# A change to a kernel

A Trainium2 kernel in Tile. Each change is traced through the code before it is run; then its result is given, and at the end why.

## The inputs

From the reference program:

~~~python
D_MODEL = 1024
BATCH = 1
SEQ = 256
DEPTH = 1
CHUNK = 64
Q_BLOCK = 128
MEM_LEN = 256
MEM_HEADS = 4
MEM_DIM = D_MODEL // MEM_HEADS
FOX_DIM = 64
FOX_W = D_MODEL // 4
FOX_HEADS = FOX_W // FOX_DIM
DIFF_QK_DIM = 32
DIFF_V_DIM = 2 * DIFF_QK_DIM
DIFF_W = D_MODEL // 4
DIFF_HEADS = DIFF_W // DIFF_V_DIM
HGRN_DIM = 128
HGRN_W = D_MODEL - FOX_W - DIFF_W
HGRN_HEADS = HGRN_W // HGRN_DIM
MIX_W = FOX_W + DIFF_W + HGRN_W
IN_SIZES = (FOX_W, FOX_W, FOX_W, FOX_HEADS, DIFF_W, DIFF_W, DIFF_W, HGRN_W, HGRN_W, HGRN_W, HGRN_W)
IN_W = sum(IN_SIZES)
N_EXPERTS = 16
N_GROUPS = 4
EXPERTS_PER_GROUP = N_EXPERTS // N_GROUPS
TOP_K = 2
EXPERT_FF = D_MODEL // 2
ALPHA = (2 * DEPTH) ** 0.25
BETA = (8 * DEPTH) ** -0.25
LN_EPS = 1e-5
kernel_name = 'hybrid_fox_diff_hgrn2_moe_encoder'
_drawn_inputs = setup_inputs
def setup_inputs(seed: int = 0) -> dict:
    key = jax.random.key(seed)
    ks = jax.random.split(key, 26)
    f32 = jnp.float32
    def nrm(k, shape, scale):
        return jax.random.normal(k, shape, f32) * scale
    d = D_MODEL
    return {
        'x': nrm(ks[0], (BATCH, SEQ, d), 1.0),
        'mem': nrm(ks[1], (BATCH, MEM_LEN, d), 1.0),
        'ln_in_g': 1.0 + nrm(ks[2], (d,), 0.02),
        'ln_in_b': nrm(ks[3], (d,), 0.02),
        'w_in': nrm(ks[4], (DEPTH, d, IN_W), d ** -0.5),
        'fox_fb': jax.random.uniform(ks[5], (DEPTH, FOX_HEADS), f32, 1.0, 3.0),
        'lam_q1': nrm(ks[6], (DEPTH, DIFF_QK_DIM), 0.1),
        'lam_k1': nrm(ks[7], (DEPTH, DIFF_QK_DIM), 0.1),
        'lam_q2': nrm(ks[8], (DEPTH, DIFF_QK_DIM), 0.1),
        'lam_k2': nrm(ks[9], (DEPTH, DIFF_QK_DIM), 0.1),
        'diff_norm_g': 1.0 + nrm(ks[10], (DEPTH, DIFF_V_DIM), 0.02),
        'hgrn_lb': nrm(ks[11], (DEPTH, HGRN_W), 0.1),
        'hgrn_norm_g': 1.0 + nrm(ks[12], (DEPTH, HGRN_DIM), 0.02),
        'w_out': nrm(ks[13], (DEPTH, MIX_W, d), BETA * MIX_W ** -0.5),
        'mem_wq': nrm(ks[14], (DEPTH, d, d), d ** -0.5),
        'mem_wk': nrm(ks[15], (DEPTH, d, d), d ** -0.5),
        'mem_wv': nrm(ks[16], (DEPTH, d, d), d ** -0.5),
        'mem_wo': nrm(ks[17], (DEPTH, d, d), BETA * d ** -0.5),
        'router_w': nrm(ks[18], (d, N_EXPERTS), d ** -0.5),
        'router_b': nrm(ks[19], (N_EXPERTS,), 0.01),
        'w1': nrm(ks[20], (DEPTH, N_EXPERTS, d, EXPERT_FF), d ** -0.5),
        'w3': nrm(ks[21], (DEPTH, N_EXPERTS, d, EXPERT_FF), d ** -0.5),
        'w2': nrm(ks[22], (DEPTH, N_EXPERTS, EXPERT_FF, d), BETA * EXPERT_FF ** -0.5),
        'ln_g': 1.0 + nrm(ks[23], (DEPTH, 3, d), 0.02),
        'ln_b': nrm(ks[24], (DEPTH, 3, d), 0.02),
    }
def setup_inputs(seed=0):
    import zlib
    import numpy as np
    out = dict(_drawn_inputs(seed))
    spreads = {}
    factors = {'lam_q1': 2.692,
     'lam_k1': 2.687,
     'lam_k2': 8.0,
     'diff_norm_g': 3.487,
     'hgrn_norm_g': 3.507}
    for name, (base, spread) in spreads.items():
        noise = np.random.default_rng([zlib.crc32(name.encode()), seed]).standard_normal(out[name].shape)
        drawn = base * np.exp(spread * noise) if base else spread * noise
        out[name] = jnp.asarray(drawn.astype(out[name].dtype))
    for name, factor in factors.items():
        out[name] = (out[name] * factor).astype(out[name].dtype)
    return out
~~~

## The kernel

This version passes the check below. Parts that the changes do not touch are left out, as marked.

~~~python
import math
from contextlib import ExitStack
import concourse.bass as bass
import concourse.tile as tile
from concourse import mybir
from concourse.masks import make_identity
from concourse._compat import with_exitstack
F32 = mybir.dt.float32
F32R = mybir.dt.float32r
BF = mybir.dt.bfloat16
I32 = mybir.dt.int32
AF = mybir.ActivationFunctionType
OP = mybir.AluOpType
AX = mybir.AxisListType
PSUM = bass.MemoryType.PSUM
P = 128
T = 256
D = 1024
KT = 8
NE = 16
FF = 512
CAP = 64
ALPHA = 2.0 ** 0.25
IALPHA = 1.0 / ALPHA
EPS = 1e-5
LAM_INIT = 0.2
NEG = -1e30
SLOT = 8 * 260
@with_exitstack
def encoder_kernel(
    ctx: ExitStack,
    tc: tile.TileContext,
    x, mem, ln_in_g, ln_in_b, w_in, fox_fb, lam_q1, lam_k1, lam_q2, lam_k2,
    diff_norm_g, hgrn_norm_g, w_out, mem_wq, mem_wk, mem_wv, mem_wo,
    router_w, router_b, w1, w3, w2, ln_g, ln_b,
    out,
    dbg=None,
):
    nc = tc.nc
    V, S, G, TE = nc.vector, nc.scalar, nc.gpsimd, nc.tensor
    def tap(name, ap):
        if dbg is not None and name in dbg:
            nc.sync.dma_start(dbg[name], ap)
    x, mem, w_in, w_out = x[0], mem[0], w_in[0], w_out[0]
    mem_wq, mem_wk, mem_wv, mem_wo = mem_wq[0], mem_wk[0], mem_wv[0], mem_wo[0]
    w1, w3, w2 = w1[0], w3[0], w2[0]
    out = out[0]
    man_ctx = ExitStack()
    man_ctx.enter_context(tc.manual_schedule())
    const = ctx.enter_context(tc.tile_pool(name="const", bufs=1))
    small = ctx.enter_context(tc.tile_pool(name="small", bufs=6))
    keep = ctx.enter_context(tc.tile_pool(name="keep", bufs=1))
    ringa = ctx.enter_context(tc.tile_pool(name="ringa", bufs=1))
    ps_ctx = ExitStack()
    pp_ = ps_ctx.enter_context(tc.tile_pool(name="pp", bufs=1, space=PSUM))
    pools = [None]
    ws = ctx.enter_context(tc.tile_pool(name="ws", bufs=1))
    xa_ctx = ExitStack()
    xa = xa_ctx.enter_context(tc.tile_pool(name="xa", bufs=1))
    mix_ctx = ExitStack()
    mix = mix_ctx.enter_context(tc.tile_pool(name="mix", bufs=1, side="right"))
    NA, NB_, NC_ = 3, 7, 6
    cnt = [0]
    class Ring:
        def __init__(self, slots):
            self.slots, self.pos = slots, 0
        def next(self, n=SLOT):
            pool, tag, bufs = self.slots[self.pos % len(self.slots)]
            self.pos += 1
            cnt[0] += 1
            return pool.tile([P, n], F32, tag=tag, name=f"w_{cnt[0]}", bufs=bufs)
    class Slots:
        def __init__(self, pool, tag, n, shape, dt=F32):
            self.pool, self.shape, self.dt = pool, shape, dt
            self.free = [f"{tag}{i}" for i in range(n)]
            self.held = {}
        def get(self, name):
            if not self.free:
                return None
            tag = self.free.pop(0)
            cnt[0] += 1
            t = self.pool.tile(self.shape, self.dt, tag=tag, name=f"{name}_{cnt[0]}", bufs=1)
            self.held[id(t)] = (tag, t)
            return t
        def need(self, name):
            while True:
                t = self.get(name)
                if t is not None:
                    return t
                yield "wait"
        def put(self, t):
            self.free.append(self.held.pop(id(t))[0])
    b1 = Slots(pp_, "b1", 2, [P, 512])
    b2 = Slots(pp_, "b2", 2, [P, 1024])
    bj = Slots(pp_, "bj", 2, [P, 512])
    x4 = Slots(mix, "x4", 2, [P, 1024])
    ring = Ring([(ringa, f"wa{i}", 1) for i in range(NA)])
    def t8(tag, dt=F32):
        cnt[0] += 1
        return xa.tile([P, KT, T], dt, tag=f"t8{tag}", name=f"t8{tag}_{cnt[0]}", bufs=1)
    def sm(shape, name, dt=F32):
        cnt[0] += 1
        return small.tile(shape, dt, tag=f"sm_{'_'.join(map(str, shape))}_{dt}", name=f"{name}_{cnt[0]}")
    def ps1(name):
        cnt[0] += 1
        return pools[0].tile([P, 512], F32, tag="p1", name=f"{name}_{cnt[0]}")
    xz = keep.tile([P, 2, D], F32, tag="xz", name="xz")
    mt = t8("A").rearrange("p k t -> p (k t)").rearrange("p (b c) -> p b c", b=2)
    for tb in range(2):
        nc.sync.dma_start(mt[:, tb, :], mem[tb * P:(tb + 1) * P, :])
    rows0 = []
    for i, a in enumerate((ln_in_g, ln_in_b)):
        rows0.append(x4.get(f"row{i}"))
        S.dma_start(rows0[i][0:1, :], a.unsqueeze(0))
    def load_w(src, c0, n, parts=1):
        t = ring.next()
        tv = t[:, :KT * n].rearrange("p (k n) -> p k n", k=KT)
        sv = src[:, c0:c0 + n].rearrange("(k p) n -> p k n", p=P)
        for i in range(parts):
            k = slice(i * KT // parts, (i + 1) * KT // parts)
            nc.sync.dma_start(tv[:, k, :], sv[:, k, :])
        return t, n
    S.preload_act_table_set("natural_log_exp_and_others")
    ident = const.tile([P, P], F32, tag="ident", name="ident")
    make_identity(nc, ident)
    gb0 = ws.tile([P, 2, D], F32, tag="act", name="gb0", bufs=2)
# ... lines 127 to 129 left out
    identb = const.tile([P, P], BF, tag="identb", name="identb")
    make_identity(nc, identb)
    epsc = const.tile([P, 2], F32, tag="epsc", name="epsc")
    G.memset(epsc[:, 0:1], EPS)
    G.memset(epsc[:, 1:2], EPS * IALPHA * IALPHA)
    rowU = mix.tile([P, 2, P], F32, tag="rowU", name="rowU")
    G.memset(rowU, 1.0)
    G.affine_select(out=rowU[:, 0, :], in_=rowU[:, 0, :], compare_op=OP.is_ge, fill=0.0,
                    base=0, pattern=[[1, P]], channel_multiplier=-1)
    rowG = mix.tile([P, 2, P], F32, tag="rowG", name="rowG")
# ... lines 140 to 142 left out
    foxm = mix.tile([P, 2, 2, P], BF, tag="foxm", name="foxm")
# ... lines 144 to 147 left out
    dfm = mix.tile([P, 3, P], BF, tag="dfm", name="dfm")
# ... lines 149 to 151 left out
    LEVELS = [128, 64, 32, 16, 8, 4, 2]
    lmask = {}
    for B in LEVELS[2:]:
        h = B // 2
        m = mix.tile([P, P // B, h], BF, tag=f"lm{B}", name=f"lm{B}")
# ... lines 157 to 162 left out
    ones_seg = mix.tile([P, 8, 64], BF, tag="ones_seg", name="ones_seg")
    G.memset(ones_seg, 1.0)
    G.memset(ones_seg[:, :, 0:1], 0.0)
    strict = const.tile([P, 2, P], BF, tag="strict", name="strict")
# ... lines 167 to 169 left out
    iota1 = const.tile([P, CAP], F32, tag="iota1", name="iota1")
    G.iota(iota1, pattern=[[1, CAP]], base=1, channel_multiplier=0,
           allow_small_or_imprecise_dtypes=True)
    grp16 = const.tile([P, NE], F32, tag="grp16", name="grp16")
    G.iota(grp16, pattern=[[1, 4], [0, 4]], base=0, channel_multiplier=0,
           allow_small_or_imprecise_dtypes=True)
    iota16 = const.tile([P, NE], F32, tag="iota16", name="iota16")
    G.iota(iota16, pattern=[[1, NE]], base=0, channel_multiplier=0,
           allow_small_or_imprecise_dtypes=True)
    def load_gb(ln, t):
        gb = t.rearrange("p (a d) -> p a d", a=2)
        for i, a in enumerate((ln_g, ln_b)):
            nc.sync.dma_start(gb[:, i, :], a[0, ln:ln + 1, :].to_broadcast([P, D]))
        return gb
    def rsqrt(dst, v, eps_ap, eps, n, beside=None):
        l = sm([P, n], "rs_l")
        S.activation(l, v, AF.Ln, bias=eps_ap)
        S.activation(dst, l, AF.Exp, scale=-0.5)
        if beside:
            beside()
        a = sm([P, n], "rs_a")
        V.scalar_tensor_tensor(a, v, eps, dst, op0=OP.add, op1=OP.mult)
        V.tensor_mul(a, a, dst)
        V.tensor_scalar(a, a, -0.5, 1.5, op0=OP.mult, op1=OP.add)
        V.tensor_mul(dst, dst, a)
    def ln_rows(dst, z, st, gb, eps_i, eps, then=None):
        mv = sm([P, 2], "mv")
        V.bn_aggr(mv, st)
        r = sm([P, 1], "rstd")
        def first(half):
            c = slice(512 * half, 512 * half + 512)
            zc = z[half] if isinstance(z, list) else z[:, c]
            V.scalar_tensor_tensor(dst[:, c], zc, mv[:, 0:1], gb[:, 0, c], op0=OP.subtract, op1=OP.mult)
# ... lines 203 to 211 left out
    def do_split(full, a):
        hi, lo = a
        S.copy(hi, full)
        V.tensor_sub(lo, full, hi.bitcast(F32))
    def to_T(src, tb, a=None, full=None):
        c0, c1 = tb * P, (tb + 1) * P
        pss = []
# ... lines 219 to 225 left out
        for half, ps in enumerate(pss):
# ... lines 227 to 236 left out
    def split_w(j, half):
        t, n = j.w
        if half == 0:
            cnt[0] += 1
            j.ws = tuple(ws.tile([P, SLOT], F32R, tag=tag, name=f"{tag}_{cnt[0]}", bufs=2) for tag in ("wh", "wl"))
        sl = slice(half * 4 * n, (half + 1) * 4 * n)
        S.copy(j.ws[0][:, sl], t[:, sl])
        V.tensor_sub(j.ws[1][:, sl], t[:, sl], j.ws[0][:, sl].bitcast(F32))
    def parts(j):
        return tuple(a[:, :KT * j.n].rearrange("p (k n) -> p k n", k=KT) for a in j.ws)
    def proj_a(o, w, cb, a):
        wh, wl = w
        ah, al = a
        c = slice(cb * P, (cb + 1) * P)
        for kt in range(KT):
            TE.matmul(o, wh[:, kt, c], ah[:, kt, :], start=(kt == 0), stop=False)
            TE.matmul(o, wh[:, kt, c], al[:, kt, :], start=False, stop=False)
        for kt in range(KT):
            TE.matmul(o, wl[:, kt, c], ah[:, kt, :], start=False, stop=(kt == KT - 1))
    def proj_b(o, w, tb, a, part=range(KT), first=True, last=True):
        wh, wl = w
        ah, al = a
        c = slice(tb * P, (tb + 1) * P)
        for n, kt in enumerate(part):
            TE.matmul(o, ah[:, kt, c], wh[:, kt, :], start=(first and n == 0), stop=False)
            TE.matmul(o, al[:, kt, c], wh[:, kt, :], start=False, stop=False)
        for n, kt in enumerate(part):
            TE.matmul(o, ah[:, kt, c], wl[:, kt, :], start=False, stop=(last and n == len(part) - 1))
    LOGEXP, SILU = "natural_log_exp_and_others", "silu_and_others"
    def preload(name):
        x = S.preload_act_table_set(name)
        if pools[0]:
            tc.keep_in_program_order(x)
    def act(dt=F32R):
        cnt[0] += 1
        return ws.tile([P, KT, T], dt, tag="act", name=f"act_{cnt[0]}", bufs=2)
    class Job:
        def __init__(self, name, src, c0, n, half, after=None):
            self.name, self.src, self.c0, self.n, self.half, self.after = name, src, c0, n, half, after
    WAIT = "wait"
    jobs, done, active = [], set(), []
    n_load, n_split, n_run = [0], [0], [0]
    AHEAD = NA
    def loads_ahead(n):
        while n_load[0] < min(n, len(jobs)):
            j = jobs[n_load[0]]
            j.w = load_w(j.src, j.c0, j.n, parts=2 if n_load[0] == 0 else 1)
            n_load[0] += 1
    def splits_ahead(n):
        while n_split[0] < min(n, 2 * len(jobs)):
            split_w(jobs[n_split[0] // 2], n_split[0] % 2)
            n_split[0] += 1
    def start(*gens):
        active.extend(gens)
    def tick():
        todo = list(active)
        while todo:
            blocked, moved = [], False
            for g in todo:
                n = len(active)
                try:
                    if next(g) == WAIT:
                        blocked.append(g)
                    else:
                        moved = True
                except StopIteration:
                    active.remove(g)
                    moved = True
                    n -= 1
                blocked += active[n:]
            todo = blocked if moved else []
    def run(n=1, extra=None, first=False):
        for _ in range(n):
            i = n_run[0]
            j = jobs[i]
            for half in range(2):
                loads_ahead(i + 1 + AHEAD)
                splits_ahead(2 * i + 2)
                if not first:
                    splits_ahead(2 * i + 3 + half)
                j.half(j, half)
                tick()
                splits_ahead(2 * i + 3 + half)
            if j.after:
                j.after(j)
            if extra:
                extra()
            done.add(j.name)
            n_run[0] += 1
    def drain():
        while active:
            tick()
    def begin(g):
        next(g)
        start(g)
    def finish(g):
        for _ in g:
            pass
    def until(*names):
        while not all(n in done for n in names):
            yield WAIT
    def rows2(t):
        return t.rearrange("p k t -> p (k t)").rearrange("p (b c) -> p b c", b=2)
    def job_a(name, src, c0, a, evac):
        def half(j, cb):
            if cb == 0:
                j.ps = bj.get(name)
            proj_a(j.ps[:, cb * T:(cb + 1) * T], parts(j), cb, a)
        def after(j):
            evac(j.ps.rearrange("p (a t) -> p a t", a=2))
            bj.put(j.ps)
        jobs.append(Job(name, src, c0, 256, half, after))
    def job_b(name, src, c0, a, evac):
        def half(j, tb):
            if tb == 0:
                j.ps = bj.get(name)
            proj_b(j.ps[:, tb * 256:(tb + 1) * 256], parts(j), tb, a)
        def after(j):
            evac(j.ps.rearrange("p (a t) -> p a t", a=2))
            bj.put(j.ps)
        jobs.append(Job(name, src, c0, 256, half, after))
    def to(op, dst):
        return lambda ps: op(dst, ps)
    def silu(dst, src):
        S.activation(dst, src, AF.Silu)
    hT = t8("B", F32R), t8("C", F32R)
    memT = t8("D", F32R), t8("E", F32R)
    kT = t8("F")
    hc = mix.tile([P, 4, T], F32, tag="hc", name="hc")
    fq = mix.tile([P, 2, T], F32, tag="fq", name="fq")
    fk = mix.tile([P, 2, T], F32, tag="fk", name="fk")
    fv = mix.tile([P, 2, 256], F32, tag="fv", name="fv")
    dq = mix.tile([P, 2, T], F32, tag="dq", name="dq")
    dk = mix.tile([P, 2, T], F32, tag="dk", name="dk")
    dv = mix.tile([P, 2, 256], F32, tag="dv", name="dv")
    lf = const.tile([P, 2, 4], F32, tag="lf", name="lf")
    h = keep.tile([P, 2, D], F32, tag="h", name="h")
    blk1 = mix.tile([P, P], F32, tag="blk1", name="blk1")
# ... lines 375 to 378 left out
    def hq(): return hold["hqk"][:, 0:4, :]
    def hk(): return hold["hqk"][:, 4:8, :]
    def hv(): return rows2(hold["hvg"][:, 0:4, :])
    def hgs(): return rows2(hold["hvg"][:, 4:8, :])
    def bc(ap, n):
        return ap.to_broadcast(list(ap.shape[:-1]) + [n])
    def hf_chain(i, ps):
# ... lines 386 to 394 left out
        V.scalar_tensor_tensor(l, psv, 0.0, e, op0=OP.min, op1=OP.subtract)
        V.scalar_tensor_tensor(k, psv, -1.0, l, op0=OP.mult, op1=OP.add)
        b1.put(ps)
        S.activation(k, k, AF.Exp)
        V.tensor_tensor_scan(hc[:, 2 * i:2 * i + 2, :].rearrange("p a t -> p (a t)"),
                             ones_seg.rearrange("p a b -> p (a b)"),
                             l.rearrange("p a t -> p (a t)"), 0.0, op0=OP.mult, op1=OP.add)
        x4.put(t)
        done.add(f"hc{i}")
    def job_hf(i):
        def half(j, cb):
            if cb == 0:
                j.ps = b1.get("hf")
            proj_a(j.ps[:, cb * T:(cb + 1) * T], parts(j), cb, hT)
        def after(j):
            if i == 0:
                preload(LOGEXP)
            start(hf_chain(i, j.ps))
        jobs.append(Job(f"hf{i}", w_in, 2052 + 256 * i, 256, half, after))
    def job_fv():
        def half(j, tb):
            ps = bj.get("fv")
            proj_b(ps[:, :260], parts(j), tb, hT)
            j.pss = ([] if tb == 0 else j.pss) + [ps]
        def after(j):
            for tb, ps in enumerate(j.pss):
                V.tensor_add(lf[:, tb, :], ps[:, 256:260], fb)
                V.tensor_copy(fv[:, tb, :], ps[:, :256])
                bj.put(ps)
            fe = sm([P, 2, 4], "fe")
            S.activation(fe, lf, AF.Abs)
            S.activation(fe, fe, AF.Exp, scale=-1.0)
            S.activation(fe, fe, AF.Ln, bias=1.0)
            V.scalar_tensor_tensor(lf, lf, 0.0, fe, op0=OP.min, op1=OP.subtract)
        jobs.append(Job("fv", w_in, 512, 260, half, after))
    def job_hi(i):
        job_b(f"hi{i}", w_in, 2564 + 256 * i, hT,
              lambda ps: V.tensor_copy(hv()[:, :, 256 * i:256 * i + 256], ps))
    def job_hg(i):
        def half(j, tb):
            if tb == 0:
                j.ps = bj.get("hg")
            proj_b(j.ps[:, tb * 256:(tb + 1) * 256], parts(j), tb, hT)
        jobs.append(Job(f"hg{i}", w_in, 3076 + 256 * i, 256, half, lambda j: begin(hg_chain(i, j.ps))))
    def hg_chain(i, ps):
        e = hgs()[:, :, 256 * i:256 * i + 256]
        psv = ps.rearrange("p (a t) -> p a t", a=2)
        S.activation(e, psv, AF.Abs)
        S.activation(e, e, AF.Exp, scale=-1.0)
        S.activation(e, e, AF.Ln, bias=1.0)
        yield
        V.scalar_tensor_tensor(e, psv, 0.0, e, op0=OP.min, op1=OP.subtract)
        S.activation(e, e, AF.Exp)
        yield
        V.tensor_mul(e, e, psv)
        bj.put(ps)
    def job_hq(i):
        job_a(f"hq{i}", w_in, 1540 + 256 * i, hT, lambda ps: silu(hq()[:, 2 * i:2 * i + 2, :], ps))
    def job_mv(i):
        def evac(ps):
            if "mv" not in hold:
                hold["mv"] = rows2(t8("A"))
            V.tensor_copy(hold["mv"][:, :, 256 * i:256 * i + 256], ps)
        job_b(f"mv{i}", mem_wv, 256 * i, memT, evac)
    def job_mk(i):
        job_a(f"mk{i}", mem_wk, 256 * i, memT, to(S.copy, kT[:, 2 * i:2 * i + 2, :]))
    def job_mq(i):
        def evac(ps):
            if "qT" not in hold:
                hold["qT"] = t8("B")
            S.copy(hold["qT"][:, 2 * i:2 * i + 2, :], ps)
        job_a(f"mq{i}", mem_wq, 256 * i, h1T, evac)
    sts = {}
    def res_mm(ln, j, i, tb, a):
        proj_b(j.ps[:, :256], parts(j), tb, a)
    def res_out(ln, j, i, tb):
        c = slice(256 * i, 256 * i + 256)
        if (ln, tb) not in sts:
            sts[ln, tb] = const.tile([P, 4, 6], F32, tag=f"st{ln}{tb}", name=f"st{ln}{tb}")
        V.scalar_tensor_tensor(xz[:, tb, c], j.ps[:, :256], IALPHA, h[:, tb, c],
                               op0=OP.mult, op1=OP.add)
        V.bn_stats(sts[ln, tb][:, i, :], xz[:, tb, c])
    def job_res(ln, wsrc, i, a):
        def half(j, tb):
            if tb == 1:
                res_out(ln, j, i, 0)
                bj.put(j.ps)
            j.ps = bj.get(f"z{i}")
            res_mm(ln, j, i, tb, a)
        def after(j):
            res_out(ln, j, i, 1)
            bj.put(j.ps)
        jobs.append(Job(f"z{ln}{i}", wsrc, 256 * i, 256, half, after))
    yTs, h1T, at = [], [], []
    ORDER = ("mk0 mk1 mk2 hq0 hq1 hf0 hf1 dq dk dv fv fq fk hg0 hi0 hg1 hi1 mk3 mv0 "
             "wo0 wo1 wo2 wo3 mv1 mv2 mq0 mq1 mq2 mq3 mv3 mo0 mo1 mo2 mo3").split()
    makers = {"mk": job_mk, "mv": job_mv, "mq": job_mq, "hq": job_hq, "hg": job_hg, "hf": job_hf, "hi": job_hi,
              "wo": lambda i: job_res(0, w_out, i, yTs), "mo": lambda i: job_res(1, mem_wo, i, at)}
    for name in ORDER:
        if name == "fv":
            job_fv()
        elif name in ("dq", "dk", "fq", "fk"):
            c0 = {"dq": 772, "dk": 1028, "fq": 0, "fk": 256}[name]
            job_a(name, w_in, c0, hT, to(S.copy, {"dq": dq, "dk": dk, "fq": fq, "fk": fk}[name]))
        elif name == "dv":
            job_b(name, w_in, 1284, hT, to(V.tensor_copy, dv))
        else:
            makers[name[:2]](int(name[2]))
    loads_ahead(1)
    nc.sync.dma_start(xz[:, 0, :], x[0:P, :])
    loads_ahead(2)
    nc.sync.dma_start(xz[:, 1, :], x[P:2 * P, :])
    rw = const.tile([P, KT, NE], F32, tag="rw", name="rw")
    rb = const.tile([P, NE], F32, tag="rb", name="rb")
    fb = const.tile([P, 4], F32, tag="fb", name="fb")
    vc = const.tile([P, 2], F32, tag="vc", name="vc")
    lamv = const.tile([P, 4, 32], F32, tag="lamv", name="lamv")
    def small_loads():
        nc.sync.dma_start(fb, fox_fb.to_broadcast([P, 4]))
        for i, a in enumerate((lam_q1, lam_k1, lam_q2, lam_k2)):
            nc.sync.dma_start(lamv[:, i, :], a.to_broadcast([P, 32]))
        nc.sync.dma_start(vc[:, 0:1], hgrn_norm_g.rearrange("o p -> p o"))
        for i in range(2):
            nc.sync.dma_start(vc[64 * i:64 * i + 64, 1:2], diff_norm_g.rearrange("o p -> p o"))
        nc.sync.dma_start(rw, router_w.rearrange("(k p) e -> p k e", p=P))
        nc.sync.dma_start(rb, router_b.unsqueeze(0).to_broadcast([P, NE]))
    for tb in range(2):
        finish(to_T(mt[:, tb, :], tb, memT))
    def ln_in_chain(tb):
        st = sm([P, 2, 6], "st")
        for c in range(2):
            V.bn_stats(st[:, c, :], xz[:, tb, c * 512:(c + 1) * 512])
        yield
        yield from ln_rows(h[:, tb, :], xz[:, tb, :], st, gb0, 0, EPS)
        yield from to_T(h[:, tb, :], tb, hT)
    splits_ahead(2)
    start(ln_in_chain(0))
    run(first=True)
    small_loads()
    start(ln_in_chain(1))
    run(2, first=True)
    drain()
    hold["hqk"], hold["hvg"] = act(F32), act(F32)
    hA = t8("A").rearrange("p k t -> p (k t)")
    A = hA[:, :1024].rearrange("p (n t) -> p n t", n=8)
    A01 = hA[:, 1024:1536].rearrange("p (n t) -> p n t", n=4)
    G.memset(hA[:, :1024], 0.0)
    def apply_level(sp, B):
        hB = B // 2
        o = hA[:, :1024].rearrange("p (n b x) -> p n b x", n=8, x=B)[:, :, :, hB:]
        i = sp.rearrange("p (n b x) -> p n b x", n=8, x=hB)
        if B >= 64:
            for b in range(P // B):
                r = slice(b * B, b * B + hB)
                V.tensor_copy(o[r, :, b, :], i[r, :, b, :])
        else:
            m = lmask[B].bitcast(mybir.dt.int16).unsqueeze(1).to_broadcast([P, 8, 64])
            V.copy_predicated(o, m.rearrange("p n (b x) -> p n b x", x=hB), i)
    def level_chain(B):
        X = yield from x4.need(f"X{B}")
# ... lines 555 to 563 left out
        elif B == 128:
# ... lines 565 to 567 left out
            S.activation(xv[:, :, :64], xv[:, :, :64], AF.Exp)
        else:
            s01 = sm([P, 4, 1], "s01")
            V.tensor_add(s01, cv[:, :, 63:64], cv[:, :, 127:128])
# ... lines 572 to 583 left out
        if B == 256:
            for n in range(4):
                TE.matmul(sp[:, n * P:(n + 1) * P], X[:, n * T:n * T + P], X[:, n * T + P:(n + 1) * T],
                          start=True, stop=True)
        else:
            for n in range(8):
                c = slice(n * P, (n + 1) * P)
# ... lines 591 to 594 left out
        if B == 256:
            S.copy(A01, sp.rearrange("p (n t) -> p n t", n=4))
        else:
            apply_level(sp, B)
        b1.put(sp)
        levels_left.discard(B)
    levels_left = {0, 256, *LEVELS}
    def diag_chain():
        sp = yield from b2.need("Sd")
        kf, qf = (a.rearrange("p a t -> p (a t)") for a in (hk(), hq()))
        for n in range(8):
            c = slice(n * P, (n + 1) * P)
            TE.matmul(sp[:, c], kf[:, c], qf[:, c], start=True, stop=True)
        yield
        V.copy_predicated(A, identb.bitcast(mybir.dt.int16).unsqueeze(1).to_broadcast([P, 8, P]),
                          sp.rearrange("p (n t) -> p n t", n=8))
        b2.put(sp)
        levels_left.discard(0)
    def hgrn_chain():
        yield from until("hc0", "hc1")
        for B in [256] + LEVELS:
# ... lines 616 to 618 left out
            if B == 256:
                start(diag_chain())
        while levels_left:
            yield WAIT
        yield from until("hi0", "hi1")
        po = yield from b2.need("ho")
        for tb in range(2):
# ... lines 626 to 653 left out
        for tb in range(2):
# ... lines 655 to 660 left out
    def y_ready():
        yield from until("hq0", "hq1", "hg0", "hg1", "hf0", "hf1", "hi0", "hi1", "dq", "dk", "dv", "fq", "fk", "fv")
        if not yTs:
            yTs.extend((t8("B", F32R), t8("C", F32R)))
    def softmax_rows(ps_view, dst_view, nh, scale, name):
        mx = sm([P, nh], name + "mx")
        V.reduce_max(mx, ps_view, axis=AX.X)
        nm = sm([P, nh], name + "nm")
        V.tensor_scalar_mul(nm, mx, -scale)
        se = sm([P, nh], name + "se")
        for i in range(nh):
            S.activation(dst_view[:, i], ps_view[:, i], AF.Exp, scale=scale,
                         bias=nm[:, i:i + 1], accum_out=se[:, i:i + 1])
        return se
    def fox_chain():
        yield from until("fv", "fq", "fk")
        L = mix.tile([P, 4, 3, P], F32, tag="w6", name="L", bufs=1)
        for hd in range(4):
# ... lines 679 to 682 left out
        fP = mix.tile([P, 1536], F32, tag="fP", name="fP", bufs=1)
        pvs = []
        for tb in range(2):
# ... lines 686 to 731 left out
        PT = mix.tile([P, 1536], F32, tag="w6", name="PT", bufs=1)
        PT0 = PT[:, :1024].rearrange("p (h t) -> p h t", h=4)
        PT1 = PT[:, 1024:1536].rearrange("p (h t) -> p h t", h=4)
        for tb, sb in ((0, 0), (1, 0), (1, 1)):
# ... lines 736 to 758 left out
    DSC = 32 ** -0.5
    dst = {}
    def diff_prep():
        dg8 = const.tile([P, 1], F32, tag="dg8", name="dg8")
        V.tensor_scalar_mul(dg8, vc[:, 1:2], 1.0 - LAM_INIT)
        V.tensor_mul(lamv[:, 0, :], lamv[:, 0, :], lamv[:, 1, :])
        V.tensor_mul(lamv[:, 1, :], lamv[:, 2, :], lamv[:, 3, :])
        ls = sm([P, 2], "ls")
        V.reduce_sum(ls, lamv[:, 0:2, :], axis=AX.X)
        S.activation(ls, ls, AF.Exp)
        lam = const.tile([P, 1], F32, tag="lam", name="lam")
        V.scalar_tensor_tensor(lam, ls[:, 0:1], LAM_INIT, ls[:, 1:2], op0=OP.add, op1=OP.subtract)
        dst["lam"], dst["g"] = lam, dg8
    de = Slots(mix, "de", 2, [P, 2, 384])
    dT_ = Slots(mix, "dT", 2, [P, 384])
    dy_ = Slots(mix, "dy", 2, [P, 1024])
    def diff_chain(hd):
        j, hj = hd // 2, hd % 2
        e = yield from de.need("e")
        psl = yield from b2.need("dl")
        for m in range(2):
            TE.matmul(psl[:, m * 512:m * 512 + 384], identb, dfm.rearrange("p a t -> p (a t)"),
                      start=True, stop=False)
        for m in range(2):
            i = 2 * hj + m
            rows = slice(32 * i, 32 * i + 32)
            bv = psl[:, m * 512:m * 512 + 384]
            TE.matmul(bv[:, 0:128], dq[rows, j, 0:128], dk[rows, j, 0:128],
                      start=False, stop=False, tile_position=(32 * i, 0))
            TE.matmul(bv[:, 128:384], dq[rows, j, 128:256], dk[rows, j, :],
                      start=False, stop=True, tile_position=(32 * i, 0))
        yield
        psv = psl.rearrange("p (m c) -> p m c", m=2)
        cs = (slice(0, 128), slice(128, 384))
        mx = sm([P, 2, 2], "dmx")
        for tb in range(2):
# ... lines 795 to 797 left out
        for tb in range(2):
# ... lines 799 to 803 left out
        V.reciprocal(se, se)
        V.tensor_scalar(se[:, 1, :], se[:, 1, :], dst["lam"], None, op0=OP.mult)
        for tb in range(2):
            V.tensor_scalar(e[:, 1, cs[tb]], e[:, 1, cs[tb]], se[:, 1, tb:tb + 1], None, op0=OP.mult)
        for tb in range(2):
            V.scalar_tensor_tensor(e[:, 0, cs[tb]], e[:, 0, cs[tb]], se[:, 0, tb:tb + 1], e[:, 1, cs[tb]],
                                   op0=OP.mult, op1=OP.subtract)
        yield
        pt = yield from b1.need("dpt")
        for q, c0 in enumerate((0, 128, 256)):
            TE.transpose(pt[:, q * P:(q + 1) * P], e[:, 0, c0:c0 + P], ident)
        de.put(e)
# ... lines 816 to 823 left out
        o = dyp[rows, :T]
        TE.matmul(o, dv[:, 0, hd * 64:(hd + 1) * 64], dT[:, 0:256], start=True, stop=False)
        TE.matmul(o[:, P:T], dv[:, 1, hd * 64:(hd + 1) * 64], dT[:, 256:384],
                  start=False, stop=True)
        dT_.put(dT)
        yield
        if hj == 0:
            dst[j] = yield from dy_.need("dy")
        while j not in dst:
            yield WAIT
        S.copy(dst[j][rows, :T], o)
# ... lines 835 to 850 left out
        V.tensor_mul(s2, s2, rs)
        V.tensor_scalar(s2, s2, -0.5, 1.5, op0=OP.mult, op1=OP.add)
        V.tensor_mul(rs, rs, s2)
        V.scalar_tensor_tensor(y, y, dst["g"], rs, op0=OP.mult, op1=OP.mult)
# ... lines 855 to 858 left out
    def diffs():
        yield from until("dq", "dk")
        diff_prep()
        for hd in range(4):
            start(diff_chain(hd))
            yield
            yield
    start(hgrn_chain(), diffs(), fox_chain())
    while "wo0" != ORDER[n_run[0]]:
        run()
    drain()
    mix_ctx.close()
    rb_pool = ctx.enter_context(tc.tile_pool(name="ringb", bufs=1, side="right"))
    ering = Ring([(rb_pool, f"wb{i}", 1) for i in range(NB_ - 1)])
    gb1 = load_gb(0, rb_pool.tile([P, 2048], F32, tag=f"wb{NB_ - 1}", name="gb1", bufs=1))
    def load_chunk(e, i, r=None):
        t = (r or ering).next(2048)
        if i < 4:
            tv = t.rearrange("p (k n) -> p k n", k=4)
            nc.sync.dma_start(tv, (w1, w3)[i // 2][e, 512 * (i % 2):512 * (i % 2) + 512, :].rearrange(
                "(k p) n -> p k n", p=P))
        else:
            tv = t.rearrange("p (k n) -> p k n", k=2)
            nc.sync.dma_start(tv, w2[e, 256 * (i - 4):256 * (i - 4) + 256, :].rearrange(
                "(k p) n -> p k n", p=P))
        return tv
    echunks = []
    for pr in range(NE // 2):
        echunks += [(2 * pr + ee, i) for ee in range(2) for i in range(4)]
        echunks += [(2 * pr + ee, 4 + i) for i in range(2) for ee in range(2)]
    n_chunk = [0]
    experts = [[[None] * 6 for _ in range(2)] for _ in range(NE // 2)]
    def expert_chunks(n):
        for _ in range(min(n, len(echunks) - n_chunk[0])):
            e, i = echunks[n_chunk[0]]
            experts[e // 2][e % 2][i] = load_chunk(e, i)
            n_chunk[0] += 1
    def expert_ahead(pr):
        expert_chunks(12 * (pr + 1) - n_chunk[0])
    EPSA = EPS * IALPHA * IALPHA
    LEAD = 8
    WARM = (4, 2, 2, 2, 6)
    def run_to(name, extra=None):
        while n_run[0] < len(ORDER) and ORDER[n_run[0]] != name:
            run(extra=extra)
    one_chunk = lambda: expert_chunks(1) if n_chunk[0] < NB_ - 1 else None
    def ln1_chain(tb):
        yield from ln_rows(h[:, tb, :], xz[:, tb, :], sts[0, tb], gb1, 1, EPSA)
        yield from to_T(h[:, tb, :], tb, h1T)
    run(4, one_chunk)
    h1T.extend((act(), act()))
    start(ln1_chain(0), ln1_chain(1))
    run_to("mq0", one_chunk)
    drain()
    tap("h1", h)
    pmx = t8("C").rearrange("p k t -> p (k t)").rearrange("p (a b c t) -> p a b c t", a=2, b=2, c=2)
    def mem_chain(hd):
        yield from until(f"mq{hd}", f"mk{hd}")
        if hd > 1:
            yield from until(f"ma{hd - 2}")
        psl = yield from b2.need("ml")
        qT = hold["qT"]
        for tb in range(2):
            for kk in range(2):
                TE.matmul(psl[:, tb * 256:(tb + 1) * 256], qT[:, 2 * hd + kk, tb * P:(tb + 1) * P],
                          kT[:, 2 * hd + kk, :], start=(kk == 0), stop=(kk == 1))
        yield
        pv, pT = pmx[:, hd % 2, 0], pmx[:, hd % 2, 1]
        se = softmax_rows(psl[:, :512].rearrange("p (b s) -> p b s", b=2), pv, 2, 1.0 / 16, "m")
        b2.put(psl)
        r = sm([P, 2], "mr")
        V.reciprocal(r, se)
        V.tensor_mul(pv, pv, bc(r.unsqueeze(2), T))
        yield
        pt = yield from b1.need("mpt")
        for sb in range(2):
            for tb in range(2):
                TE.transpose(pt[:, sb * T + tb * P:sb * T + (tb + 1) * P], pv[:, tb, sb * P:(sb + 1) * P], ident)
        yield
        (S.copy if hd % 2 else V.tensor_copy)(pT, pt.rearrange("p (s t) -> p s t", s=2))
        b1.put(pt)
        yield
        yield from until(f"mv{hd}")
        pa = yield from b1.need("ma")
        for dd in range(2):
            d = 2 * hd + dd
            for sb in range(2):
                TE.matmul(pa[:, dd * T:(dd + 1) * T], hold["mv"][:, sb, d * P:(d + 1) * P],
                          pT[:, sb, :], start=(sb == 0), stop=(sb == 1))
        done.add(f"ma{hd}")
        yield
        if not at:
            at.extend((act(), act()))
        do_split(pa.rearrange("p (k t) -> p k t", k=2), [a[:, 2 * hd:2 * hd + 2, :] for a in at])
        b1.put(pa)
    start(*(mem_chain(hd) for hd in range(4)))
    run_to("mo0", one_chunk)
    drain()
    expert_chunks(NB_ - 1 - n_chunk[0])
    loads_ahead(len(jobs))
    xa_ctx.close()
    rc_pool = ctx.enter_context(tc.tile_pool(name="ringc", bufs=1, reuse_waits="tile"))
    ering.slots += [(rb_pool, f"wb{NB_ - 1}", 1)] + [(rc_pool, f"wc{i}", 1) for i in range(NC_ - 2)]
    gb2 = load_gb(1, rc_pool.tile([P, 2048], F32, tag=f"wc{NC_ - 2}", name="gb2", bufs=1))
    h2T = rc_pool.tile([P, KT, T], F32, tag=f"wc{NC_ - 1}", name="h2T", bufs=1)
    run(2, lambda: expert_chunks(2))
    i = n_run[0]
    splits_ahead(2 * i + 4)
    js = jobs[i:i + 2]
    scores = const.tile([P, 2, NE], F32, tag="scores", name="scores")
    selb = const.tile([P, 2, NE], BF, tag="selb", name="selb")
    gate = const.tile([P, 2, NE], F32, tag="gate", name="gate")
    pos = const.tile([P, 2, NE], F32, tag="pos", name="pos")
    pgT = const.tile([P, 2, P], F32R, tag="pgT", name="pgT")
    poh = const.tile([P, 2, 2 * P], F32R, tag="poh", name="poh")
    gs8 = const.tile([P, 2, 8], F32, tag="gs8", name="gs8")
    V.memset(gs8, NEG)
    pp = pp_.tile([P, 1024], F32, tag="b20", name="pos", bufs=1)
    lgs = pp_.tile([P, 1024], F32, tag="b21", name="lg", bufs=1)
    def logits(tb, kts):
        lg = lgs[:, tb * 512:tb * 512 + NE]
        for kt in kts:
            TE.matmul(lg, h2T[:, kt, tb * P:(tb + 1) * P], rw[:, kt, :], start=(kt == 0), stop=(kt == KT - 1))
    def route(tb):
        z = sm([P, NE], "z")
        S.activation(z, lgs[:, tb * 512:tb * 512 + NE], AF.Exp, scale=-1.0)
        yield
        V.tensor_scalar_add(z, z, 1.0)
        yield
        sc = scores[:, tb, :]
        V.reciprocal(sc, z)
        yield
        biased = sm([P, 4, 4], "biased")
        bf = biased.rearrange("p g e -> p (g e)")
        V.tensor_add(bf, sc, rb)
        yield
# ... lines 995 to 1001 left out
        def top(src, n):
            m8 = sm([P, 8], "m8")
            i8 = sm([P, 8], "i8", mybir.dt.uint32)
            f8 = sm([P, 8], "f8")
            V.max(m8, src)
            yield
            V.max_index(i8, m8, src)
            yield
            V.tensor_copy(f8[:, 0:n], i8[:, 0:n])
            yield
            return f8
# ... lines 1013 to 1019 left out
        se = selb[:, tb, :]
        V.tensor_scalar(se, iota16, f8[:, 0:1], None, op0=OP.is_equal)
        yield
        V.scalar_tensor_tensor(se, iota16, f8[:, 1:2], se, op0=OP.is_equal, op1=OP.add)
        o = pp[:, tb * NE:(tb + 1) * NE]
        if tb == 0:
            TE.matmul(o, strict[:, 0, :], selb[:, 0, :], start=True, stop=True)
        else:
            TE.matmul(o, strict[:, 1, :], selb[:, 0, :], start=True, stop=False)
            TE.matmul(o, strict[:, 0, :], selb[:, 1, :], start=False, stop=True)
        yield
        V.scalar_tensor_tensor(pos[:, tb, :], o, 1.0, selb[:, tb, :], op0=OP.add, op1=OP.mult)
        yield
    def gates(tb):
        oh = sm([P, NE], "oh")
        V.tensor_mul(oh, selb[:, tb, :], scores[:, tb, :])
        gsum = sm([P, 1], "gsum")
        V.reduce_sum(gsum, oh, axis=AX.X)
        V.reciprocal(gsum, gsum)
        V.tensor_scalar(gate[:, tb, :], oh, gsum, IALPHA, op0=OP.mult, op1=OP.mult)
    h2p = [None, None]
    def gather_mm(q, tb, xgs):
        V.tensor_tensor(poh[:, tb].rearrange("p (e c) -> p e c", e=4),
                        iota1.unsqueeze(1).to_broadcast([P, 4, CAP]),
                        bc(pos[:, tb, 4 * q:4 * q + 4].unsqueeze(2), CAP), op=OP.is_equal)
        for kt in range(KT):
            for i in range(2):
                TE.matmul(xgs[kt // 2][:, kt % 2 * 256:(kt % 2 + 1) * 256], h2p[i][:, tb, kt * P:(kt + 1) * P],
                          poh[:, tb], start=(tb == 0 and kt % 2 == 0 and i == 0),
                          stop=(tb == 1 and kt % 2 == 1 and i == 1))
    def tr_half(tb, half):
        ps = b1.get("tr")
        for k in range(4):
            kt = 4 * half + k
            TE.transpose(ps[:, k * P:(k + 1) * P], h[:, tb, kt * P:(kt + 1) * P], ident)
        S.copy(h2T[:, 4 * half:4 * half + 4, tb * P:(tb + 1) * P], ps.rearrange("p (k t) -> p k t", k=4))
        b1.put(ps)
    def warm(n):
        for _ in range(n):
            TE.matmul(pp[:, 512:640], ident, ident, start=True, stop=True)
    def z_mm(n, tb):
        j = js[n]
        j.ps = bj.get("z")
        res_mm(1, j, 2 + n, tb, at)
    def z_out(n, tb):
        res_out(1, js[n], 2 + n, tb)
        bj.put(js[n].ps)
    z_mm(0, 0)
    z_out(0, 0)
    z_mm(1, 0)
    z_out(1, 0)
    z_mm(0, 1)
    l = ln_rows(h[:, 0, :], xz[:, 0, :], sts[1, 0], gb2, 1, EPSA)
    next(l)
    z_out(0, 1)
    finish(l)
    z_mm(1, 1)
    ering.slots += ring.slots + [(ws, "wl", 2)] * 2
    expert_chunks(NA + 3)
    ering.slots += [(rc_pool, f"wc{i}", 1) for i in (NC_ - 2, NC_ - 1)]
    tr_half(0, 0)
    tr_half(0, 1)
    logits(0, range(KT))
    warm(WARM[0])
    z_out(1, 1)
    r0, r1 = route(0), route(1)
    l = ln_rows(h[:, 1, :], xz[:, 1, :], sts[1, 1], gb2, 1, EPSA)
    next(l)
    h2p[0] = ws.tile([P, 2, D], F32R, tag="act", name="h2hi", bufs=2)
    S.copy(h2p[0][:, 0, :], h[:, 0, :])
    tr_half(1, 0)
    warm(WARM[1])
    logits(1, range(4))
    warm(WARM[2])
    next(r0)
    finish(l)
    tr_half(1, 1)
    warm(WARM[3])
    logits(1, range(4, KT))
    warm(WARM[4])
    h2p[1] = keep.tile([P, 2, D], F32R, tag="xz", name="h2lo")
    G.tensor_sub(h2p[1][:, 0, :], h[:, 0, :], h2p[0][:, 0, :].bitcast(F32))
    for _ in range(LEAD):
        next(r0)
    next(r1)
    S.copy(h2p[0][:, 1, :], h[:, 1, :])
    G.tensor_sub(h2p[1][:, 1, :], h[:, 1, :], h2p[0][:, 1, :].bitcast(F32))
    for _ in r0:
        next(r1)
    xgs0 = [b1.get("xg"), b1.get("xg"), bj.get("xg"), bj.get("xg")]
    gather_mm(0, 0, xgs0)
    finish(r1)
    gather_mm(0, 1, xgs0)
    for tb in range(2):
# ... lines 1114 to 1117 left out
    xg4 = ws.tile([P, KT, 2 * P], F32, tag="wh", name="xg4", bufs=2)
    def gather_out(xgs):
        for i in range(4):
            (S.copy, V.tensor_copy)[i % 2](xg4[:, 2 * i:2 * i + 2, :], xgs[i].rearrange("p (k t) -> p k t", k=2))
    gather_out(xgs0)
    pc = pp[:, 2 * NE:3 * NE]
    TE.matmul(pc, strict[:, 1, :], selb[:, 0, :], start=True, stop=False)
    TE.matmul(pc, strict[:, 1, :], selb[:, 1, :], start=False, stop=True)
    cmax = sm([P, 1], "cmax")
    V.reduce_max(cmax, pc, axis=AX.X)
    cmaxi = const.tile([P, 1], I32, tag="cmaxi", name="cmaxi")
    V.tensor_copy(cmaxi, cmax)
    preload(SILU)
    expert_chunks(2)
    man_ctx.close()
    ps_ctx.close()
    pools[0] = ctx.enter_context(tc.tile_pool(name="p8", bufs=8, space=PSUM, reuse_waits="tile"))
    yhl = ws.tile([P, 2, D], F32R, tag="wh", name="yhl", bufs=2)
    pk = ws.tile([P, 4, 256], F32, tag="act", name="pk", bufs=2)
    gsl = const.tile([P, NE // 2], F32, tag="gsl", name="gsl")
    def gather(q):
        xgs = [ps1("xg") for _ in range(4)]
        for tb in range(2):
            gather_mm(q, tb, xgs)
        gather_out(xgs)
    def by_slots(pr):
        gt = ps1("gt")
        p = poh[:, :, pr % 2 * P:(pr % 2 + 1) * P].bitcast(F32)
        for tb in range(2):
            TE.transpose(gt[:, tb * P:(tb + 1) * P], p[:, tb], ident)
        for tb in range(2):
            TE.matmul(gt[:, 2 * P:2 * P + 2], p[:, tb], gate[:, tb, 2 * pr:2 * pr + 2], start=(tb == 0), stop=(tb == 1))
        V.tensor_copy(pgT, gt[:, :2 * P].rearrange("p (b t) -> p b t", b=2))
        for ee in range(2):
            r = slice(64 * ee, 64 * ee + 64)
            V.tensor_copy(gsl[r, pr:pr + 1], gt[r, 2 * P + ee:2 * P + ee + 1])
    def stage1(pr, ee, we):
        hp = []
        for wi in range(2):
            hps = ps1(f"h{wi}")
            for kt in range(KT):
                for half in range(2):
                    TE.matmul(hps[64 * half:64 * half + 64, :256], xg4[:, kt, (2 * (pr % 2) + ee) * CAP:(2 * (pr % 2) + ee + 1) * CAP],
                              we[2 * wi + kt // 4][:, kt % 4, half * 256:half * 256 + 256],
                              start=(kt == 0), stop=(kt == KT - 1))
            hp.append(hps)
        hid = pk[:, ee]
        S.activation(hid, hp[0][:, :256], AF.Silu)
        V.tensor_mul(hid, hid, hp[1][:, :256])
    def hid_T(ee):
        hid = pk[:, ee]
        hps = ps1("hidT")
        for c in range(2):
            TE.transpose(hps[:, c * P:(c + 1) * P], hid[:, c * P:(c + 1) * P], ident)
        hidT = pk[:, 2 + ee].rearrange("p (c f s) -> p c f s", c=2, f=2)
        S.copy(hidT, hps[:, :2 * P].rearrange("p (c f s) -> p c f s", c=2, f=2))
        return hidT
    def stage2(pr, hidTs, wss, cps):
# ... lines 1176 to 1187 left out
        for tb in range(2):
            for half in range(2):
                c = slice(half * 512, half * 512 + 512)
                cp = ps1("cp") if cps is None else cps[tb][half]
                for i in range(2):
                    TE.matmul(cp, pgT[:, tb, :], yhl[:, i, c], start=(cps is None and i == 0), stop=(i == 1))
                if cps is None:
                    V.tensor_add(h[:, tb, c], cp, h[:, tb, c])
    def overflow(slots):
        hx, hid2 = (slots[i][0].tile([P, 2048], F32, tag=slots[i][1], name=f"ov{i}", bufs=slots[i][2])
                    for i in range(2))
        hx = hx.rearrange("p (k t) -> p k t", k=KT)
        hid2 = hid2.rearrange("p (a b c) -> p a b c", a=2, b=2)
        wr = Ring(slots[2:])
        for tb in range(2):
            finish(to_T(h2p[0][:, tb, :].bitcast(F32), tb, full=hx))
# ... lines 1204 to 1210 left out
        go = scores
        V.tensor_scalar(go, pos, float(CAP), None, op0=OP.is_gt)
        V.tensor_mul(go, go, gate)
        for e in range(NE):
            for wi in range(2):
                we = [load_chunk(e, 2 * wi + i, wr) for i in range(2)]
                for tb in range(2):
                    hps = ps1(f"oh{wi}")
                    for kt in range(KT):
                        TE.matmul(hps, hx[:, kt, tb * P:(tb + 1) * P], we[kt // 4][:, kt % 4, :],
                                  start=(kt == 0), stop=(kt == KT - 1))
# ... lines 1222 to 1240 left out
    LAST = NE // 2 - 1
    rv = nc.values_load(cmaxi[0:1, 0:1], min_val=0, max_val=T)
    for pr in range(NE // 2):
        expert_ahead(pr + 1)
        if pr == LAST:
            n = len(ering.slots)
            rest = [ering.slots[(ering.pos + i) % n] for i in range(n - 12)]
            gb3, rows = (rest[i][0].tile([P, 2048], F32, tag=rest[i][1], name=f"gb3{i}", bufs=rest[i][2])
# ... lines 1249 to 1272 left out
    for tb in range(2):
# ... lines 1274 to 1278 left out
_INS = ['x', 'mem', 'ln_in_g', 'ln_in_b', 'w_in', 'fox_fb', 'lam_q1', 'lam_k1', 'lam_q2', 'lam_k2',
        'diff_norm_g', 'hgrn_norm_g', 'w_out', 'mem_wq', 'mem_wk', 'mem_wv', 'mem_wo',
        'router_w', 'router_b', 'w1', 'w3', 'w2', 'ln_g', 'ln_b']
_OUTS = [((1, 256, 1024), 'float32')]
def kernel(**inputs):
# ... lines 1284 to 1290 left out
    for name in _INS:
        a = _np.ascontiguousarray(inputs[name])
        arrays[f"in_{name}_dram"] = a
        args.append(nc.dram_tensor(f"in_{name}_dram", a.shape, _mybir.dt.from_np(a.dtype), kind="ExternalInput").ap())
    for i, (shape, dtype) in enumerate(_OUTS):
        dt = _mybir.dt.from_np(_np.dtype(dtype))
        args.append(nc.dram_tensor(f"out_{i}_dram", shape, dt, kind="ExternalOutput").ap())
# ... lines 1298 to 1303 left out
~~~

## The check

Each version is built for the chip and then run in the instruction-level simulator with its race detector on. The run must end, and the outputs must be finite and agree with the reference within bounds. A version can fail by a data race, a semaphore race, a deadlock, NaN or inf, wrong values, a read of memory that it has not written, or a refusal by the build. The simulator fills memory that was never written with NaN and refuses most reads of bytes that still belong to an earlier tile. Tile gives a tile its slot at its first write; tiles of one tag take their slots in the order in which the code first writes them, while other ready work may be reordered; a deadlock over slots is found when the kernel is built.

## Change 1, to the kernel above

~~~diff
--- before.py
+++ after.py
@@ -55,8 +55,7 @@
     pp_ = ps_ctx.enter_context(tc.tile_pool(name="pp", bufs=1, space=PSUM))
     pools = [None]
     ws = ctx.enter_context(tc.tile_pool(name="ws", bufs=1))
-    xa_ctx = ExitStack()
-    xa = xa_ctx.enter_context(tc.tile_pool(name="xa", bufs=1))
+    xa = ctx.enter_context(tc.tile_pool(name="xa", bufs=1))
     mix_ctx = ExitStack()
     mix = mix_ctx.enter_context(tc.tile_pool(name="mix", bufs=1, side="right"))
     NA, NB_, NC_ = 3, 7, 6
@@ -467,11 +466,11 @@
     sts = {}
     def res_mm(ln, j, i, tb, a):
         proj_b(j.ps[:, :256], parts(j), tb, a)
-    def res_out(ln, j, i, tb):
+    def res_out(ln, j, i, tb, ps=None):
         c = slice(256 * i, 256 * i + 256)
         if (ln, tb) not in sts:
             sts[ln, tb] = const.tile([P, 4, 6], F32, tag=f"st{ln}{tb}", name=f"st{ln}{tb}")
-        V.scalar_tensor_tensor(xz[:, tb, c], j.ps[:, :256], IALPHA, h[:, tb, c],
+        V.scalar_tensor_tensor(xz[:, tb, c], j.ps[:, :256] if ps is None else ps, IALPHA, h[:, tb, c],
                                op0=OP.mult, op1=OP.add)
         V.bn_stats(sts[ln, tb][:, i, :], xz[:, tb, c])
     def job_res(ln, wsrc, i, a):
@@ -487,7 +486,7 @@
         jobs.append(Job(f"z{ln}{i}", wsrc, 256 * i, 256, half, after))
     yTs, h1T, at = [], [], []
     ORDER = ("mk0 mk1 mk2 hq0 hq1 hf0 hf1 dq dk dv fv fq fk hg0 hi0 hg1 hi1 mk3 mv0 "
-             "wo0 wo1 wo2 wo3 mv1 mv2 mq0 mq1 mq2 mq3 mv3 mo0 mo1 mo2 mo3").split()
+             "wo0 wo1 wo2 wo3 mv1 mv2 mv3 mq0 mq1 mq2 mq3 mo0 mo1 mo2 mo3").split()
     makers = {"mk": job_mk, "mv": job_mv, "mq": job_mq, "hq": job_hq, "hg": job_hg, "hf": job_hf, "hi": job_hi,
               "wo": lambda i: job_res(0, w_out, i, yTs), "mo": lambda i: job_res(1, mem_wo, i, at)}
     for name in ORDER:
@@ -952,16 +951,33 @@
         do_split(pa.rearrange("p (k t) -> p k t", k=2), [a[:, 2 * hd:2 * hd + 2, :] for a in at])
         b1.put(pa)
     start(*(mem_chain(hd) for hd in range(4)))
-    run_to("mo0", one_chunk)
+    ering.slots += [(rb_pool, f"wb{NB_ - 1}", 1)] + [(xa, f"t8{t}", 1) for t in "DE"]
+    def xa_chunk():
+        if n_chunk[0] < NB_ + 2:
+            expert_chunks(1)
+    run_to("mo0", xa_chunk)
+    i = n_run[0]
+    js = jobs[i:i + 2]
+    for j in js:
+        loads_ahead(i + 2 + AHEAD)
+        j.ps = bj.get("z")
+        for tb in range(2):
+            splits_ahead(2 * i + 4)
+            proj_b(j.ps[:, tb * 256:(tb + 1) * 256], parts(j), tb, at, range(6), tb == 0, False)
+            tick()
     drain()
-    expert_chunks(NB_ - 1 - n_chunk[0])
-    loads_ahead(len(jobs))
-    xa_ctx.close()
-    rc_pool = ctx.enter_context(tc.tile_pool(name="ringc", bufs=1, reuse_waits="tile"))
-    ering.slots += [(rb_pool, f"wb{NB_ - 1}", 1)] + [(rc_pool, f"wc{i}", 1) for i in range(NC_ - 2)]
-    gb2 = load_gb(1, rc_pool.tile([P, 2048], F32, tag=f"wc{NC_ - 2}", name="gb2", bufs=1))
-    h2T = rc_pool.tile([P, KT, T], F32, tag=f"wc{NC_ - 1}", name="h2T", bufs=1)
-    run(2, lambda: expert_chunks(2))
+    ering.slots += [(xa, f"t8{t}", 1) for t in "FB"]
+    expert_chunks(NB_ + 4 - n_chunk[0])
+    for n, j in enumerate(js):
+        for tb in range(2):
+            proj_b(j.ps[:, tb * 256:(tb + 1) * 256], parts(j), tb, at, range(6, 8), False, tb == 1)
+        splits_ahead(2 * i + 5 + n)
+        for tb in range(2):
+            res_out(1, j, n, tb, j.ps[:, tb * 256:(tb + 1) * 256])
+        bj.put(j.ps)
+        n_run[0] += 1
+    gb2 = load_gb(1, t8("A").rearrange("p k t -> p (k t)"))
+    h2T = t8("C")
     i = n_run[0]
     splits_ahead(2 * i + 4)
     js = jobs[i:i + 2]
@@ -1076,7 +1092,7 @@
     z_mm(1, 1)
     ering.slots += ring.slots + [(ws, "wl", 2)] * 2
     expert_chunks(NA + 3)
-    ering.slots += [(rc_pool, f"wc{i}", 1) for i in (NC_ - 2, NC_ - 1)]
+    ering.slots += [(xa, "t8A", 1), (xa, "t8C", 1)]
     tr_half(0, 0)
     tr_half(0, 1)
     logits(0, range(KT))
~~~

### Trace

**1. The diff, hunk by hunk.**
- `xa` opens on `ctx` and never closes. Its tags are t8A to t8F, 8·256·4 = 8192 bytes each.
- `res_out` gains `ps=None`, an optional PSUM operand.
- `ORDER` moves mv3 ahead of mq0.
- The phase after `start(mem_chain…)` appends wb6, t8D and t8E to `ering`, and mq0..mq3 load chunks through `xa_chunk`. Two residual jobs run by hand, kt 0..5 first and kt 6..7 after `drain()`. Slots t8F and t8B are added, and `gb2` and `h2T` take t8A and t8C. The `ringc` pool goes.
- The last hunk appends t8A and t8C in place of wc4 and wc5.

**2. Space.** Did keeping `xa` cost room? `ringc` held NC_ = 6 tags of 8192 bytes, and `xa` holds six of 8192. The one replaces the other after `xa_ctx.close()`, so the sum does not grow. `load_chunk` asks for `[P, 2048]` F32, also 8192 bytes, so the shared tags keep their size. No fault here.

**3. The mv3 move.** mv3 reads `memT` (t8D, t8E) and writes `hold["mv"]`, created in mv0 on t8A. All mk and mv jobs now precede `run_to("mq0", one_chunk)`'s end, and `drain()` follows. The last readers of t8D and t8E are therefore traced before chunks 7 and 8 are written there. wb6 held `gb1`, read by `ln1_chain`, which is drained too. These three reuses are ordered.

**4. t8F, t8B, t8A, t8C.** kT (F) and qT (B) are read by `mem_chain`'s first matmuls; mv (A) and pmx (C) by its later ones. All new tiles on these tags are first written after the second `drain()`. Tile's release waits cover the reuse.

**5. Raw weight ring and splits.** With i = index of mo0, `loads_ahead(i + 2 + AHEAD)` is capped at i+4 jobs, so job i+3 takes job i's raw slot. Job i's two splits were made by the previous `run`: 2(i−1)+3+1 = 2i+2. `splits_ahead(2 * i + 4)` fills the second `wh`/`wl` pair for job i+1. Half 0 of job i+2 is split under n = 0, only after all of job i's matmuls. This order closes.

**6. PSUM accumulation of the hand-run jobs.** Each `j.ps` is one 512-column bank, and two `bj` slots exist, both returned by mq jobs. tb 0 passes `first=True`, tb 1 passes `tb == 0` = False. Does tb 1 accumulate onto stale data? The Trainium skill's PSUM page says a `first_mm` matmul clears the bits of the whole 2 KiB bank, and a later matmul without it overwrites where bits are clear. tb 1's columns 256..511 are thus overwritten first and then added to. kt 6..7 use no start and accumulate. The arithmetic of the flags holds. `res_out` gives VectorE one PSUM input, with `h` in SBUF, which is legal.

**7. Who has written `at` when the first `proj_b(..., at, range(6), ...)` is issued?** That call reads `ah[:, kt, c]` and `al[:, kt, c]` for kt 0..5, which are heads 0, 1 and 2. The writer is `do_split(pa…, [a[:, 2 * hd:2 * hd + 2, :] for a in at])`, at each chain's end.

`tick` advances each unblocked generator by one yield; only generators that returned WAIT are tried again in that tick. `run` ticks twice per job and adds the name to `done` after both. The ticks after `start` are:
- 1, 2: mq0
- 3, 4: mq1
- 5, 6: mq2
- 7, 8: mq3

Head 0: mq0 is done after tick 2. Tick 3 does logits, tick 4 softmax, tick 5 transposes, tick 6 the copy to pT, tick 7 the `pa` matmuls and `ma0`, tick 8 `at.extend` and the split of kt 0..1.

Head 1: mq1 is done after tick 4. Tick 5 logits, 6 softmax, 7 transposes, 8 copy, 9 `pa`, 10 the split of kt 2..3.

Head 2: mq2 is done after tick 6 and `ma0` appears earlier in tick 7's pass. Tick 7 logits, 8 softmax, 9 transposes, 10 copy, 11 `pa`, 12 the split of kt 4..5.

`run_to("mo0")` ends after tick 8. `at` is non-empty, so the unpacking works.

**8. Following the reads.** For j = js[0], tb = 0, `proj_b` is issued between ticks 8 and 9. kt 0 and 1 are written. At kt 2 the operand `ah[:, 2, 0:128]` has no writer yet; its first writer is issued in tick 10. kt 4 and 5 get theirs in tick 12. js[0] with tb = 1 comes after tick 9, and kt 2..5 are still unwritten. js[1] with tb = 0 comes after tick 10 and lacks kt 4..5; with tb = 1, after tick 11, it lacks them too.

Can slot stalls speed a chain up? No: contention for `b1` or `b2` only delays. Can dependency tracking repair it? The read is traced first, so the later `do_split` is ordered after the read, not before it. The `act` slots last held `h1T`, so those bytes carry another tile's data. In the old code `drain()` stood before any mo job; now it stands after these matmuls.

**9. Chunk counts.** Chunks 0..5 fill wb0..wb5, and mv3's `one_chunk` adds none. `xa_chunk` gives 6, 7, 8 on wb6, D, E; `expert_chunks(11 - 9)` gives 9 and 10 on F and B. Then 11 slots are full, where the earlier code had loaded 10 of 11. Five slots are appended, but `expert_chunks(NA + 3)` loads six: positions 11..15 take them, and position 16 % 16 = 0 is wb0. wb0 still holds chunk 0, whose stage 1 readers come later.

The new tile must wait for those readers, while this DMA lies in the `manual_schedule` region and they follow its close. Chunk 18 lands on wb0 again (18 % 18). Whether this is a slot deadlock at build or only a stalled sync queue depends on how the manual region treats a slot that is not free. The printed lines do not settle it: pair 0 already has chunks 0..11, so its PE work needs nothing behind the blocked DMA.

**10. Last hunk and tail.** Position 17 of 18 is t8C, after `h2T`'s readers in `logits`. In the last pair, 96 % 18 = 6 gives slots 6..11, outside the last twelve chunks. The lines using them are partly left out.

**11. Weighing.** Two faults stand. The wb0 reuse may be refused at build as a deadlock, but that rests on builder behaviour not shown. The early read of `at` for kt 2..5 follows from the printed tick counts on every schedule that keeps the traced dependencies. The forecast is a read of bytes not yet written in `at`, with a slot deadlock as the main rival.

Verdict before the run: it reads memory that it has not written, or goes out of bounds (chance of passing: 4 in 100).

### Result

The version read memory that it had not written, or went out of bounds.

~~~text
RuntimeError: Attempt to read data for sbuf tensor act_247_2675 (id: 240) accessed memory that's potentially conflicting with
  - act_192_2148 (line 271, id: 195)
~~~

## Trying a fix

Steps 7 and 8 found it: `act_247_2675` is one of the `at` pair, read before its later `do_split` calls, and `act_192_2148` an earlier `act` tile on that slot. Heads 0 to 2 must split first. Step 9's sixth chunk, on wb0, is mended too.

~~~diff
--- before.py
+++ after.py
@@ -950,4 +950,5 @@
             at.extend((act(), act()))
         do_split(pa.rearrange("p (k t) -> p k t", k=2), [a[:, 2 * hd:2 * hd + 2, :] for a in at])
+        done.add(f"at{hd}")
         b1.put(pa)
     start(*(mem_chain(hd) for hd in range(4)))
@@ -957,4 +958,6 @@
             expert_chunks(1)
     run_to("mo0", xa_chunk)
+    while not all(f"at{hd}" in done for hd in range(3)):
+        tick()
     i = n_run[0]
     js = jobs[i:i + 2]
@@ -1092,5 +1095,5 @@
     z_mm(1, 1)
     ering.slots += ring.slots + [(ws, "wl", 2)] * 2
-    expert_chunks(NA + 3)
+    expert_chunks(NA + 2)
     ering.slots += [(xa, "t8A", 1), (xa, "t8C", 1)]
     tr_half(0, 0)
~~~

The loop runs ticks 9 to 12, so kt 0..5 are split before the first `range(6)` call; head 3 keeps ticks 13 and 14 beside those matmuls, and kt 6..7 wait for `drain()`. Chunks 11..15 fill sixteen slots, and 16 and 17 take t8A and t8C, the total of 18 that the passing kernel had. What remains is a fault hidden in the shared `xa` slots or the split PSUM groups, whose flags match `gather_mm`. A pass is likely. Chance of passing: 85 in 100.

The patched version passed the check.

The run confirms that with three heads split first the early read is gone and that 18 chunks build and pass; it was not run on a chip. The patch cures the fault, but ticks 9 to 12 no longer run between the mo matmuls, and even kt 0 and 1 wait for head 2. "mended too" is unproven: the failing version was built with step 9's wb0 load, and no run tested that hunk alone. With `NA + 2`, `expert_chunks(2)` no longer asks for chunk 18.

## Why change 1 failed

The deciding rule is Tile's, not a line of the kernel: it tracks dependencies in the order in which the instructions are traced, so a split traced after the `proj_b` waits for that read, and not the reverse. In the passing kernel the `drain()` before the first mo job had every split of `at` traced before any mo matmul read it.

A chip would be harmed too (not run): by the code, TensorE would multiply stale bytes into the residual sum, with nothing to stop it.

The trace in hindsight. Steps 7 and 8 decided it, and their recounted ticks hold. Step 8 says only that the `act` slots last held `h1T`; that follows from the printed `act()` calls, while the message alone does not prove it. Step 9's count is right, but its doubt about a deadlock at build is settled: the failing version reached the simulator, so it had been built, and step 11's main rival did not occur. The patched version avoids that wb0 load, so its pass says nothing more about it. Step 10 left the last pair's users of slots 6..11 to omitted lines.

To carry over. When matmuls are moved ahead of a `drain()` that completed generator chains, every slice that they read must have its write traced first. Either count the ticks up to each read and compare them with the tick in which each kt slice is written, or, as the patch does, tick until a name added after each write is in `done`. A non-empty `at` shows only that the tiles exist.
